# A change to a kernel

A Trainium2 kernel in Tile for eight cores. Each change is traced through the code before it is run; then its result is given, and at the end why.

## The inputs

From the reference program:

~~~python
D_MODEL = 2048
BATCH = 1
SEQ = 256
DEPTH = 1
CHUNK = 64
N_MEM = 256
POOL_WINDOWS = (2, 4, 8, 16)
POOL_GROUPS = len(POOL_WINDOWS)
POOL_WIDTH = D_MODEL
POOL_GROUP_DIM = POOL_WIDTH // POOL_GROUPS
SSD_EXPAND = 2
SSD_INNER = SSD_EXPAND * D_MODEL
SSD_HEAD_DIM = 64
SSD_HEADS = SSD_INNER // SSD_HEAD_DIM
SSD_GROUPS = 8
SSD_STATE = 128
SSD_CONV = 4
SSD_CONV_DIM = SSD_INNER + 2 * SSD_GROUPS * SSD_STATE
N_BRANCH = 2
IN_COLS = POOL_WIDTH + SSD_INNER + SSD_CONV_DIM + SSD_HEADS + N_BRANCH * D_MODEL
X_HEADS = 4
X_HEAD_DIM = 128
X_WIDTH = X_HEADS * X_HEAD_DIM
D_FF = 5632
EPS = 1e-6
kernel_name = "hybrid_pool_ssd_macaron_sandwich_block"
~~~

The reference program's inputs, by name, type and shape, before any split over the cores:

~~~text
x: bfloat16 [1, 256, 2048]
mem: bfloat16 [1, 256, 2048]
ffn1_pre_g: bfloat16 [1, 2048]
ffn1_w1: bfloat16 [1, 2048, 5632]
ffn1_w3: bfloat16 [1, 2048, 5632]
ffn1_w2: bfloat16 [1, 5632, 2048]
ffn1_post_g: bfloat16 [1, 2048]
mix_pre_g: bfloat16 [1, 2048]
w_in: bfloat16 [1, 2048, 16448]
b_gate: bfloat16 [1, 4096]
pool_w: bfloat16 [1, 4, 512, 512]
pool_scale: bfloat16 [1, 2048]
w_pool_out: bfloat16 [1, 2048, 2048]
conv_w: bfloat16 [1, 4, 6144]
conv_b: bfloat16 [1, 6144]
dt_bias: bfloat16 [1, 64]
a_log: bfloat16 [1, 64]
d_skip: bfloat16 [1, 64]
ssd_norm_g: bfloat16 [1, 4096]
w_ssd_out: bfloat16 [1, 4096, 2048]
w_mix_out: bfloat16 [1, 2048, 2048]
mix_post_g: bfloat16 [1, 2048]
xattn_pre_g: bfloat16 [1, 2048]
mem_norm_g: bfloat16 [1, 2048]
w_q: bfloat16 [1, 2048, 512]
w_k: bfloat16 [1, 2048, 512]
w_v: bfloat16 [1, 2048, 512]
w_xo: bfloat16 [1, 512, 2048]
xattn_post_g: bfloat16 [1, 2048]
ffn2_pre_g: bfloat16 [1, 2048]
ffn2_w1: bfloat16 [1, 2048, 5632]
ffn2_w3: bfloat16 [1, 2048, 5632]
ffn2_w2: bfloat16 [1, 5632, 2048]
ffn2_post_g: bfloat16 [1, 2048]
~~~

## The kernel

This version passes the check below. Parts that the changes do not touch are left out, as marked.

~~~python
import numpy as np
import ml_dtypes
import concourse.bass as bass
from concourse import mybir
BF = mybir.dt.bfloat16
F32 = mybir.dt.float32
H = mybir.dt.float16
I32 = mybir.dt.int32
ALU = mybir.AluOpType
ACT = mybir.ActivationFunctionType
AX = mybir.AxisListType
GROUPS = [list(range(8))]
ALL = ("core_a", "core_b", "hbm")
EPS = 1e-6
D = 2048
# ... lines 16 to 21 left out
def input_shard_spec():
    return {
# ... lines 24 to 27 left out
        "ffn2_w1": (None, None, ALL),
        "ffn2_w3": (None, None, ALL),
        "ffn2_w2": (None, ALL, None),
        "pool_w": (None, ("core_a", "core_b"), "hbm", None),
# ... lines 32 to 42 left out
def _consts():
    i = np.arange(128)
    ident = np.eye(128)
    upper = (i[:, None] <= i[None, :]).astype(np.float32)
    strict = (i[:, None] > i[None, :]).astype(np.float32)
    ones = np.ones((128, 128))
    sel = (i[:, None] % 16 == np.arange(16)[None, :]).astype(np.float32)
    c = np.concatenate([ident, upper, strict, ones, ones / D, ones / 512.0, sel], axis=1)
    return c.astype(np.float16)
def _pool_table():
    t = np.arange(256)
    out = np.zeros((8, 128, 3, 128), np.float32)
    for pid in range(8):
        w = (2, 4, 8, 16)[pid // 2]
        lo = np.maximum(t + 1 - w, 0)
        cnt = (t + 1 - lo).astype(np.float32)
        s = np.arange(256)
        m = ((s[:, None] <= t[None, :]) & (s[:, None] >= lo[None, :])) / cnt[None, :]
        m = m - np.eye(256)
# ... lines 62 to 64 left out
    return out.reshape(8 * 128, 3 * 128).astype(np.float16)
def kernel(tc, ins, outs):
    with tc.sbuf_pool(name="sb", bufs=1) as sb, tc.psum_pool(name="pp", bufs=8) as pp:
        Kernel(tc, ins, outs, sb, pp).build()
class Order:
    def __init__(self):
        self.now, self.tasks, self.events, self.pending = 0.0, [], {}, []
    def add(self, rank, gen):
        self.tasks.append([rank, gen, self.now, None])
    def fire(self, name, delay):
        self.pending.append((name, delay))
    def run(self):
        while self.tasks:
            def usable(t):
                return max(t[2], self.events.get(t[3], 1e9) if t[3] else 0.0)
            ready = [t for t in self.tasks if usable(t) <= self.now]
            if not ready:
                self.now = min(usable(t) for t in self.tasks)
                assert self.now < 1e8, [t[3] for t in self.tasks]
# ... lines 84 to 93 left out
                r = (0.0, 0.0)
            self.now += r[0]
            t[2] = self.now + r[1]
            for n, d in self.pending:
                self.events[n] = self.now + d
            self.pending = []
class Kernel:
# ... lines 101 to 107 stand in the diff
        full = 512 if dtype == F32 else 1024
        t = self.pp.tile([128, full], dtype, name=name, tag="ps")
        v = t[0:shape[0], 0:n]
        if len(shape) == 3:
            v = v.rearrange("p (a b) -> p a b", a=shape[1])
        return v
    def big(self, name, dtype=H):
        return self.sb.tile([128, 2048], dtype, name=name, tag="big4", bufs=BIG)
    def wt(self, name):
        return self.sb.tile([128, 8320], BF, name=name, tag="wt", bufs=NWT)
    def t2k(self, name, dtype=F32):
        n = 512 if dtype == F32 else 1024
        return self.sb.tile([128, n], dtype, name=name, tag="t2k", bufs=5)
    def t1k(self, name, dtype=H):
        n = 256 if dtype == F32 else 512
        return self.sb.tile([128, n], dtype, name=name, tag="t1k", bufs=7)
    def mm(self, out, lhsT, rhs, start, stop, after=None):
        r = self.nc.tensor.matmul(out, lhsT, rhs, start=start, stop=stop, skip_group_check=True)
        if after is not None:
            self.tc.add_manual_dep(
# ... lines 128 to 153 stand in the diff
            for o, i in pairs:
                n += cc.remote_dma_broadcast_einops(o, i, remote_sem=r, repeat=repeat, rearrange=rearrange, sizes=sizes)
            cc.wait_inc(r, n, acquire=[o for o, _ in pairs])
    def setup(self):
        nc, sb, ins = self.nc, self.sb, self.ins
        pg = nc.gpsimd.partition_id()
        ctab = nc.inline_tensor(_consts(), name="ctab")
# ... lines 161 to 167 left out
        self.identB = sb.tile([128, 128], BF, name="identB")
        nc.vector.tensor_copy(self.identB[:], self.ident)
        self.selB = sb.tile([128, 16], BF, name="selB")
        nc.vector.tensor_copy(self.selB[:], self.sel)
        self.onesDB = sb.tile([128, 128], BF, name="onesDB")
        nc.vector.tensor_copy(self.onesDB[:], self.onesD)
        self.ones512B = sb.tile([128, 128], BF, name="ones512B")
        nc.vector.tensor_copy(self.ones512B[:], self.ones512)
        self.gT = sb.tile([128, 8, 16], F32, name="gT")
        names = ["ffn1_pre_g", "ffn1_post_g", "mix_pre_g", "mix_post_g", "xattn_pre_g", "xattn_post_g", "ffn2_pre_g", "ffn2_post_g"]
        self.g = {nme: self.gT[:, v, :] for v, nme in enumerate(names)}
        row0 = sb.tile([16, 128], BF, name="row0", tag="t256", bufs=3)
        nc.scalar.dma_start(row0[:], ins[names[0]][0, :].rearrange("(k p) -> k p", p=128))
        p0 = self.ps([128, 16], BF, "gps0")
        nc.tensor.transpose(p0, row0[:], self.identB[0:16, 0:16])
        nc.vector.tensor_copy(self.gT[:, 0, :], p0)
        rows = sb.tile([128, 128], BF, name="rows", tag="t256", bufs=3)
        for v, nme in enumerate(names):
            if v:
                nc.gpsimd.dma_start(rows[(v - 1) * 16:v * 16, :], ins[nme][0, :].rearrange("(k p) -> k p", p=128))
        rows2 = sb.tile([128, 128], BF, name="rows2", tag="t256", bufs=3)
        nc.gpsimd.memset(rows2[:], 0.0)
        memg = sb.tile([128, 16], BF, name="memg")
        nc.gpsimd.dma_start(memg[:], ins["mem_norm_g"][0, :].rearrange("(p k) -> p k", p=128))
        self.memg = sb.tile([128, 16], F32, name="memgf")
        cw = ins["conv_w"][0]
# ... lines 194 to 198 left out
        nc.gpsimd.dma_start(rows2[40:44, :], ins["ssd_norm_g"][0, :].rearrange("(k p) -> k p", p=128))
        nc.gpsimd.dma_start(rows2[44:48, :], ins["pool_scale"][0, :].rearrange("(k p) -> k p", p=128))
        bt = sb.tile([64, 128], BF, name="biasR")
        nc.gpsimd.memset(bt[:], 0.0)
        cb, bg = ins["conv_b"], ins["b_gate"]
        for r, src in ((0, cb[:, bass.ds(pg * 512, 512)]), (4, cb[:, bass.ds(4096 + pg * 128, 128)]),
# ... lines 205 to 207 left out
            nc.gpsimd.dma_start(bt[r:r + v.shape[0], :], v)
        hv = sb.tile([128, 3, 8], BF, name="hv")
        for i, nme in enumerate(("dt_bias", "a_log", "d_skip")):
            nc.gpsimd.dma_start(hv[:, i, :], ins[nme][0, :].partition_broadcast(128))
        self.Mp = sb.tile([128, 3, 128], H, name="Mp")
        nc.gpsimd.dma_start(self.Mp[:].rearrange("p a b -> p (a b)"), ptab[bass.ds(pg * 128, 128), :])
        xo = sb.tile([32, 2048], BF, name="xo", tag="big4", bufs=BIG)
        for h in range(2):
            nc.gpsimd.dma_start(xo[h * 16:(h + 1) * 16, :], ins["x"][0, bass.ds(h * 128 + pg * 16, 16), :])
        self.memgb = memg
        self.pre = rows, rows2, bt, hv, xo
    def setup2(self):
        nc, sb = self.nc, self.sb
        rows, rows2, bt, hv, xo = self.pre
        p1 = self.ps([128, 112], BF, "gps")
# ... lines 223 to 225 left out
        p2 = self.ps([128, 128], BF, "gps2")
# ... lines 227 to 231 left out
        for nme in ("ffn1_post_g", "ffn2_post_g"):
            nc.vector.tensor_scalar(self.g[nme], self.g[nme], 0.5, None, ALU.mult)
        nc.vector.tensor_scalar(bt[0:32, :], bt[0:32, :], 0.5, None, ALU.mult)
# ... lines 235 to 238 left out
        nc.vector.tensor_scalar(self.negA[:], self.negA[:], -1.0, None, ALU.mult)
        self.hD = sb.tile([128, 8], F32, name="hD")
        nc.vector.tensor_scalar(self.hD[:], hv[:, 2, :], 1.0, None, ALU.mult)
        self.diag = sb.tile([128, 24, 128], BF, name="diag")
        for j in range(4):
            for i in range(6):
                col = 16 + j * 4 + i if i < 4 else (32 + j if i == 4 else 36 + j)
                nc.vector.tensor_scalar(self.diag[:, j * 6 + i, :], self.identB[:], self.vT[:, col:col + 1], 0.5, ALU.mult, ALU.mult)
        p3 = self.ps([128, 16, 32], BF, "xops")
# ... lines 248 to 250 left out
        for h in range(2):
            t = sb.tile([128, 16, 16], F32, name=f"hT{h}")
            nc.vector.tensor_copy(t[:], p3[:, :, h * 16:(h + 1) * 16])
            self.hT.append(t)
    def row_stats(self, src, name):
        xt = src
        sq = self.big(name + "sq", BF)
        ss = self.sb.tile([128, 2], F32, name=name + "ss", tag="ss2", bufs=3)
        self.nc.scalar.activation(sq[:], xt, ACT.Square, accum_out=ss[:, 0:1])
        return ss
    def row_scale(self, src, ss, name):
        self.rsqrt(ss[:, 1:2], ss[:, 0:1], 1.0 / D)
        xn = self.big(name + "n")
        self.nc.vector.tensor_scalar(xn[:], src, ss[:, 1:2], None, ALU.mult)
        return xn
    def row_flip(self, xn, dst, gain, name, cs=range(4), strided=False):
        nc = self.nc
        for c in cs:
            p = self.ps([128, 4, 128], H, name + "T")
            for k in range(4):
                kk = c * 4 + k
                nc.tensor.transpose(p[:, k, :], xn[:].rearrange("t (p k) -> t k p", k=16)[:, kk, :] if strided
                                    else xn[:, kk * 128:(kk + 1) * 128], self.ident)
            if c % 2 == 0:
                nc.vector.tensor_tensor(dst[:, c * 4:c * 4 + 4, :], p, self.bc(gain[:, c * 4:c * 4 + 4], 2, 128), ALU.mult)
            else:
                for k in range(4):
                    kk = c * 4 + k
                    nc.scalar.activation(dst[:, kk, :], p[:, k, :], ACT.Copy, scale=gain[:, kk:kk + 1])
    def load_w13(self, w1, w3, gs=(0, 1, 2)):
        if 0 in gs:
            self.wgs.append([])
        for g in gs:
            if g == 2:
                continue
            t = self.wt(f"wg{g}")[:, 0:8192].rearrange("p (k n) -> p k n", k=16)
            for k in range(0, 16, 4):
                for i, w in enumerate((w1, w3)):
                    self.load(t[:, k:k + 4, i * 256:(i + 1) * 256],
                              w[0, k * 128:(k + 4) * 128, g * 256:(g + 1) * 256].rearrange("(k p) n -> p k n", p=128))
            self.wgs[-1].append(t)
        if 2 not in gs:
            return
        t = self.wt("wg2")[:, 0:6144].rearrange("p (k n) -> p k n", k=16)
        for k in (slice(0, 8), slice(8, 16)):
            r1, r3 = (w[0].rearrange("(k p) n -> p k n", p=128)[:, k, :] for w in (w1, w3))
            self.load(t[:, k, 0:192], r1[:, :, 512:704])
            self.load(t[:, k, 192:384], r3[:, :, 512:704])
        self.wgs[-1].append(t)
    def load_w2(self, w2):
        ts = [self.wt(f"w2{i}")[:, 0:6144].rearrange("p (k n) -> p k n", k=3) for i in range(2)]
        for k in range(5):
            self.load(ts[k // 3][:, k % 3, :], w2[0, k * 128:(k + 1) * 128, :])
        self.load(ts[1][0:64, 2, :], w2[0, 640:704, :])
        self.w2s.append([ts[k // 3][:, k % 3, :] if k < 5 else ts[1][0:64, 2, :] for k in range(6)])
# ... lines 306 to 308 left out
    def gate_pair(self, a, b, hid):
        nc = self.nc
        shape = list(a.shape)
        n = int(np.prod(shape[1:]))
        th = self.t1k("th", F32)[0:shape[0], 0:n]
        if len(shape) == 3:
            th = th.rearrange("p (a b) -> p a b", a=shape[1])
        nc.scalar.activation(th, a, ACT.Tanh, scale=0.5)
        nc.vector.scalar_tensor_tensor(th, th, 1.0, a, ALU.add, ALU.mult)
        nc.vector.scalar_tensor_tensor(hid, th, 0.5, b, ALU.mult, ALU.mult)
    def tail_pair(self, a, hid4, hid5):
        nc = self.nc
        n = a[0].shape[1]
# ... lines 322 to 328 left out
    def up_both(self, xT, g):
        hid = self.hid1
        if g < 2:
            accs = [self.ps([128, 2, 256], name=f"acc{j}") for j in range(2)]
            first = [None, None]
            for k in range(KT):
                for j in range(2):
                    for i in range(2):
                        r = self.mm(accs[j][:, i, :], self.wcol(g, k, j, i), xT[:, k, :], start=(k == 0 and i == 0),
                                    stop=(k == KT - 1), after=first[j])
# ... lines 339 to 342 left out
        a = [self.ps([128, 256], name=f"acc{j}") for j in range(3)]
# ... lines 344 to 347 left out
    def ffn_up(self, h, u):
        hid = self.hid2[:, :, h * 128:(h + 1) * 128]
        for g in range(3):
            acc = self.ps([128, 4, 128], name="acc")
# ... lines 352 to 360 left out
    def down(self, h, lhs, ws, name, dtype=H, scale=1.0):
        f = self.big(name, dtype)
        n = len(ws)
        for cg in range(4):
            p = self.ps([128, 512], name=name + "ps")
            for k, w in enumerate(ws):
                q = w.shape[0]
                self.mm(p, lhs[0:q, k, :], w[:, cg * 512:(cg + 1) * 512], start=(k == 0), stop=(k == n - 1))
            if cg % 2 == 0:
                self.nc.vector.tensor_scalar(f[:, cg * 512:(cg + 1) * 512], p, scale, None, ALU.mult)
            else:
                self.nc.scalar.activation(f[:, cg * 512:(cg + 1) * 512], p, ACT.Copy, scale=scale)
# ... lines 373 to 379 stand in the diff
    def ush(u, k):
        return u[:].rearrange("p (r k t) -> p r k t", r=8, k=16)[:, :, k, :]
    def reduce_tokens(self, h, dtype=H):
        rv = self.rv[h]
        sel = self.sel if dtype == H else self.selB[:]
        p = self.ps([128, 16, 16], name="fT")
        for k in range(KT):
            self.mm(p[:, k, :], rv[:, k * 128:(k + 1) * 128], sel, start=True, stop=True)
        return p
    def meansq(self, sq):
        p = self.ps([128, 16], name="ssq")
        for k in range(KT):
            self.mm(p, self.onesDB[:], sq[:, k, :], start=(k == 0), stop=(k == KT - 1))
        return p
    def rsqrt(self, out, in_, scale=1.0):
        v = self.nc.vector
        n = int(np.prod(out.shape[1:]))
        x = self.sb.tile([128, 128], F32, name="nx", tag="nx", bufs=1)[0:out.shape[0], 0:n]
        q = self.sb.tile([128, 128], F32, name="nq", tag="nq", bufs=1)[0:out.shape[0], 0:n]
        v.tensor_scalar(x, in_, scale, EPS, ALU.mult, ALU.add)
        v.tensor_scalar(out.bitcast(I32), x.bitcast(I32), -0.5, 1597463007.0, ALU.mult, ALU.add)
        for _ in range(2):
            v.tensor_tensor(q, out, out, ALU.mult)
            v.scalar_tensor_tensor(q, q, -0.5, x, ALU.mult, ALU.mult)
            v.scalar_tensor_tensor(out, q, 1.5, out, ALU.add, ALU.mult)
    def rstd(self, p, eps, n=16):
        r = self.sb.tile([128, 16], F32, name="rstd", tag="rstd", bufs=4)
        self.rsqrt(r[:, 0:n], p)
        return r
    def bnd_tile(self, name, dtype=F32):
        return self.sb.tile([128, 16, 16], dtype, name=name, tag="bf" if dtype == F32 else "bb", bufs=3)
    def post_norm(self, p, h, gpost):
        nc = self.nc
        sq = self.bnd_tile("sq", BF)
        nc.scalar.activation(sq[:], p, ACT.Square)
        fg = self.bnd_tile("fg")
        nc.vector.tensor_tensor(fg[:], p, self.bc(gpost, 2, 16), ALU.mult)
        yield 0.42, 1.0
        r = self.rstd(self.meansq(sq), EPS)
        nc.vector.tensor_tensor(fg[:], fg[:], self.bc(r[:], 1, 16), ALU.mult)
        nc.vector.tensor_tensor(self.hT[h][:], self.hT[h][:], fg[:], ALU.add)
    def pre_norm(self, h, gpre, dtype=H):
        nc = self.nc
        sq = self.bnd_tile("sq2", BF)
        nc.scalar.activation(sq[:], self.hT[h][:], ACT.Square)
        hg = self.bnd_tile("hg")
        nc.vector.tensor_tensor(hg[:], self.hT[h][:], self.bc(gpre, 2, 16), ALU.mult)
        yield 0.42, 3.6
        r = self.rstd(self.meansq(sq), EPS)
        u = self.bnd_tile("u", dtype)
        nc.vector.tensor_tensor(u[:], hg[:], self.bc(r[:], 1, 16), ALU.mult)
# ... lines 431 to 437 stand in the diff
        yield f"rs{h}"
        p = self.reduce_tokens(h)
        yield from self.post_norm(p, h, self.g["ffn1_post_g"])
        yield from self.pre_norm(h, self.g["mix_pre_g"])
        self.gather_u(h)
        yield 0.42, 0.0
    def load_kv(self, part):
        ins = self.ins
        if part == 0:
            t = self.wt("kvw")
            self.memr = t[:, 4096:6144]
            self.load(self.memr, ins["mem"][0])
            self.wkv = [t[:, i * 2048:(i + 1) * 2048].rearrange("p (k n) -> p k n", k=16) for i in range(2)]
            return
        for i, nme in enumerate(("w_k", "w_v")):
            self.load(self.wkv[i], ins[nme][0].rearrange("(p k) n -> p k n", p=128))
    def memory_norm(self):
        self.mt = self.big("memT")
        ss = self.row_stats(self.memr, "mem")
        self.memn = self.row_scale(self.memr, ss, "mem")
    def memory_kv(self, part):
        nc, sb = self.nc, self.sb
        mv = self.mt[:].rearrange("p (k t) -> p k t", k=16)
        for c in () if part else range(2):
            self.row_flip(self.memn, mv, self.memg, "mem", (2 * c, 2 * c + 1), True)
            yield 0.55, 0.0
        if not part:
            return
        kv = sb.tile([128, 2, 128], H, name="kv")
        for i in range(2):
            wv = self.wkv[i]
            p = self.ps([128, 128], name="kvps")
            for k in range(KT):
                if i == 0:
                    self.mm(p, wv[:, k, :], mv[:, k, :], start=(k == 0), stop=(k == KT - 1))
                else:
                    self.mm(p, mv[:, k, :], wv[:, k, :], start=(k == 0), stop=(k == KT - 1))
            nc.vector.tensor_copy(kv[:, i, :], p)
# ... lines 476 to 503 stand in the diff
        self.load(self.pw[:], ins["pool_w"][0, 0].rearrange("(k p) n -> p k n", p=128))
        m1, m2 = self.wt("m1"), self.wt("m2")
        wp = m1[:, 0:4096].rearrange("p (k n) -> p k n", k=16)
# ... lines 507 to 516 stand in the diff
            self.load(self.wmix[k], ins["w_mix_out"][0, k * 128:(k + 1) * 128, :])
    def silu(self, acc, dst, n, half):
        nc = self.nc
        th = self.t2k("th2")[:, 0:n * 128].rearrange("p (a b) -> p a b", a=n)
        nc.scalar.activation(th, acc, ACT.Tanh, scale=half)
        nc.vector.scalar_tensor_tensor(dst, th, 1.0, acc, ALU.add, ALU.mult)
    def cols(self, name, h, n, w, o, bias=None):
        u = self.us[h]
        p = self.ps([128, n, 128], name=name)
        self.acc[name] = p
        for i in range(n):
            if bias is not None:
                self.bias_mm(p[:, i, :], bias + i)
            for k in range(KT):
                self.mm(p[:, i, :], w[:, k, o + i * 128:o + (i + 1) * 128], self.ush(u, k),
                        start=(bias is None and k == 0), stop=(k == KT - 1))
            if i < n - 1:
                yield 1.06, 0.0
    def proj(self, h):
        nc, sb, st, order = self.nc, self.sb, self.st[h], self.order
        u = self.us[h]
        xb = sb.tile([128, 6, 131], H, name=f"xb{h}", tag="xb", bufs=2)
        if h == 0:
            nc.gpsimd.memset(xb[:, :, 0:3], 0.0)
# ... lines 541 to 546 stand in the diff
        nc.vector.tensor_copy(uc[:].rearrange("p (k r t) -> p r k t", k=16, r=8),
                              u[:].rearrange("p (r k t) -> p r k t", r=8, k=16))
        order.fire(f"bc{h}", 0.6)
        yield 1.06, 0.0
        p = self.ps([128, 264], name="pdt")
        for k in range(KT):
            self.mm(p, uc[:, k * 128:(k + 1) * 128], self.wbc[:, k, 256:520], start=(k == 0), stop=(k == KT - 1))
        pN = sb.tile([128, 256], H, name=f"pN{h}", tag="pN", bufs=2)
        dt = sb.tile([128, 4, 8], F32, name=f"dt{h}", tag="dt", bufs=2)
        nc.vector.tensor_tensor(dt[:, 0, :], p[:, 256:264], self.dtb, ALU.add)
# ... lines 557 to 559 left out
        nc.vector.scalar_tensor_tensor(dt[:, 0, :], dt[:, 0, :], 0.0, dt[:, 1, :], ALU.max, ALU.add)
        nc.vector.tensor_tensor(dt[:, 2, :], dt[:, 0, :], self.negA[:], ALU.mult)
        nc.scalar.copy(pN[:], p[:, 0:256])
        ua = self.t2k("ua", H)
        uav = ua[:].rearrange("p (a b) -> p a b", a=8)
        for r in range(8):
            nc.vector.tensor_scalar(uav[:, r, :], self.U, dt[:, 2, r:r + 1], None, ALU.mult)
        ab = sb.tile([128, 8], H, name="ab", tag="ab", bufs=2)
        nc.vector.tensor_copy(ab[:], dt[:, 2, :])
# ... lines 569 to 579 stand in the diff
        st["zs"] = zs
        order.fire(f"z{h}", 1.5)
        yield 1.06, 0.0
    def proj_gates(self, h):
        yield from self.cols("gt", h, 4, self.wga, 0, bias=32)
        tg = self.t2k("tg")
        self.nc.scalar.activation(tg[:], self.acc["gt"].rearrange("p a b -> p (a b)"), ACT.Tanh, scale=0.5)
        self.st[h]["tg"] = tg
        self.order.fire(f"g{h}", 1.0)
        yield 1.06, 0.0
    def pool(self, h):
        nc, st = self.nc, self.st
        yield f"dt{h}"
        p = self.ps([128, 2, 128], name="poolps")
# ... lines 594 to 601 left out
        nc.scalar.copy(pT[:], p)
        yield 0.2, 0.6
        q = self.ps([128, 4, 128], name="mixps")
        for j in range(4):
            for i in range(2):
                self.mm(q[:, j, :], self.pw[:, i, j * 128:(j + 1) * 128], pT[:, i, :], start=(i == 0), stop=(i == 1))
        mx = self.t1k("mx")
        mxv = mx[:].rearrange("p (a b) -> p a b", a=4)
# ... lines 610 to 616 stand in the diff
    def ssd(self, h):
        nc, sb, st = self.nc, self.sb, self.st
        s = st[h]
        sT = sb.tile([128, 6, 128], H, name=f"sT{h}", tag="sT", bufs=2)
        s["sT"] = sT
        s["w"] = []
        def conv(i0, n):
            cv = self.ps([128, n, 128], name="cv")
# ... lines 625 to 630 left out
        def decay(srcs, cb, name):
            e = self.t2k(name, H)
            ev = e[:].rearrange("p (a b) -> p a b", a=8)
            for b in range(2):
                p = self.ps([128, 4, 128], name=name + "ps")
# ... lines 636 to 638 left out
            nc.vector.tensor_tensor(ev, ev, self.bc(cb, 1, 8), ALU.mult)
            return ev
        yield f"bc{h}"
        conv(4, 2)
        yield 0.66, 1.2
        p = self.ps([128, 128], name="cb")
        self.mm(p, sT[:, 4, :], sT[:, 5, :], start=True, stop=True)
        cbm = sb.tile([128, 128], H, name="cbm", tag="t256", bufs=3)
        nc.vector.tensor_tensor(cbm[:], p, self.mask, ALU.mult)
        if h == 1:
            p = self.ps([128, 128], name="cb2")
# ... lines 650 to 655 left out
        s["w"].append((h, decay(lambda b: [(self.Mst, uav[:, b * 4:(b + 1) * 4, :])], cbm[:], "ed")))
        yield 0.53, 0.0
        if h == 1:
            a0 = st[0]["ab"]
            s["w"].append((0, decay(lambda b: [(self.Mst, self.bc(a0[:, b * 4:(b + 1) * 4], 2, 128)),
                                               (self.ones, uav[:, b * 4:(b + 1) * 4, :])], cb2[:], "eo")))
            yield 1.06, 0.0
        yield f"xs{h}"
        conv(0, 4)
        yield 1.3, 1.7
        xp = self.ps([128, 512], H, name="xN")
# ... lines 667 to 670 left out
        nc.vector.tensor_tensor(X[:].rearrange("p (a b) -> p a b", a=8), xv, self.bc(dt[:, 0, :], 2, 64), ALU.mult)
        xD = self.t1k("xD")
        nc.vector.tensor_tensor(xD[:].rearrange("p (a b) -> p a b", a=8), xv, self.bc(self.hD[:], 2, 64), ALU.mult)
        s["X"] = X
        yield 0.27, 1.6
        y = self.ps([128, 4, 128], name="yT")
        first = None
        for i in range(4):
            r = self.mm(y[:, i, :], xD[:, i * 128:(i + 1) * 128], self.ident, start=(i == 0), stop=False, after=first)
            first = first or r
        for n, (src, wv) in enumerate(s["w"]):
            X = st[src]["X"]
            for r in range(8):
                o = (r % 2) * 64
                self.mm(y[o:o + 64, r // 2, :], X[:, r * 64:(r + 1) * 64], wv[:, r, :], start=False,
                        stop=(n == len(s["w"]) - 1), after=first)
# ... lines 687 to 689 left out
        nc.vector.scalar_tensor_tensor(yg[:], y.rearrange("p a b -> p (a b)"), 0.5, s["zs"][:], ALU.mult, ALU.mult)
        sq = self.t1k("ysq", BF)
        nc.scalar.activation(sq[:], yg[:], ACT.Square)
        yield 0.0, 1.4
        p = self.ps([128, 128], name="yss")
        for i in range(4):
            self.mm(p, self.ones512B[:], sq[:, i * 128:(i + 1) * 128], start=(i == 0), stop=(i == 3))
        rs = sb.tile([128, 128], F32, name="yrs", tag="yrs", bufs=1)
        self.rsqrt(rs[:], p)
        yn = self.t1k("yn")
        for i in range(4):
            c = slice(i * 128, (i + 1) * 128)
            nc.vector.scalar_tensor_tensor(yn[:, c], yg[:, c], self.ng[:, i:i + 1], rs[:], ALU.mult, ALU.mult)
# ... lines 703 to 715 stand in the diff
            nc.vector.tensor_tensor(v[:, :, 0, :], v[:, :, 0, :], v[:, :, 1, :], ALU.add)
        yield 0.0, 1.3
        ya = self.ps([128, 2, 128], name="ya")
        for c in range(2):
            cc = slice(c * 128, (c + 1) * 128)
            for k in range(KT):
                g, i = k // 4, k % 4
                rv = s["rp"][i // 2][:].rearrange("p (r k t) -> p r k t", r=8, k=2)[:, 2 * g, i % 2, :]
                self.mm(ya[:, c, :], self.wp[:, k, cc], rv, start=(k == 0), stop=(k == KT - 1))
# ... lines 725 to 727 left out
        nc.vector.scalar_tensor_tensor(ma[:], s["tg"][:, 0:256], 1.0, ya.rearrange("p a b -> p (a b)"), ALU.add, ALU.mult)
        yield f"ry{h}"
        yb = self.ps([128, 2, 128], name="yb")
        m = sb.tile([128, 2, 128], H, name="m", tag="m", bufs=1)
        mb = self.t1k("mb", F32)
        for c in range(2):
            cc = slice(c * 128, (c + 1) * 128)
            n = 0
            for i in range(4):
                for r in range(8):
                    rv = s["ry"][i // 2][:].rearrange("p (r k t) -> p r k t", r=8, k=2)[:, r, i % 2, :]
                    self.mm(yb[:, c, :], self.ws[:, r * 4 + i, cc], rv, start=(n == 0), stop=(n == 31))
                    n += 1
            nc.vector.scalar_tensor_tensor(mb[:, cc], s["tg"][:, 256 + c * 128:384 + c * 128], 1.0, yb[:, c, :], ALU.add, ALU.mult)
            nc.vector.tensor_tensor(m[:, c, :], ma[:, cc], mb[:, cc], ALU.add)
            yield 2.12, (0.7 if c else 0.0)
        yield from self.down(h, m, self.wmix, f"mp{h}", scale=0.5)
    def load_xattn(self):
# ... lines 746 to 753 stand in the diff
            self.load(self.wxo[hd], ins["w_xo"][0, hd * 128:(hd + 1) * 128, :])
    def chain2(self, h):
        nc, sb = self.nc, self.sb
        yield f"m{h}"
        yield f"rs{h}"
        p = self.reduce_tokens(h)
# ... lines 760 to 765 stand in the diff
            for k in range(KT):
                self.mm(p[:, hd, :], self.wq[:, k, hd * 128:(hd + 1) * 128], u[:, k, :], start=(k == 0), stop=(k == KT - 1))
        qT = sb.tile([128, 4, 32], H, name="qT", tag="qT", bufs=1)
        nc.vector.memset(qT[:], 0.0)
        nc.vector.tensor_copy(qT[:, :, 0:16], p)
        yield 1.7, 0.5
        sc = self.ps([128, 256], name="sc")
        for hd in range(4):
            self.mm(sc[hd * 32:(hd + 1) * 32, :].rearrange("p (a m) -> p a m", a=2), qT[:, hd, :],
                    self.kva[:, 2 * hd:2 * hd + 2, 0, :], start=True, stop=True)
        st = sb.tile([128, 4], F32, name="sst", tag="sst", bufs=2)
        scale = 1.0 / float(np.sqrt(128.0))
        nc.vector.reduce_max(st[:, 0:1], sc, axis=AX.X)
        nc.vector.tensor_scalar(st[:, 1:2], st[:, 0:1], -scale, None, ALU.mult)
        ex = self.t1k("ex", F32)
        nc.scalar.activation(ex[:], sc, ACT.Exp, bias=st[:, 1:2], scale=scale, accum_out=st[:, 2:3])
        nc.vector.reciprocal(st[:, 3:4], st[:, 2:3])
        pr = sb.tile([128, 256], H, name="pr", tag="pr", bufs=1)
        nc.vector.tensor_scalar(pr[:], ex[:], st[:, 3:4], None, ALU.mult)
        yield 0.2, 2.0
        tp = self.ps([128, 2, 128], H, name="prT")
# ... lines 787 to 791 left out
        op = self.ps([128, 4, 16], name="ops")
        for hd in range(4):
            for a in range(2):
                self.mm(op[:, hd, :], self.kva[:, 2 * hd + a, 1, :], pT[:, a, hd * 32:hd * 32 + 16], start=(a == 0), stop=(a == 1))
# ... lines 796 to 798 left out
        ap = self.ps([128, 16, 16], name="ap")
# ... lines 800 to 804 left out
        yield from self.pre_norm(h, self.g["ffn2_pre_g"], BF)
        self.gather_u(h, BF)
        self.order.fire(f"v{h}", 2.6 + AGLAT)
        yield 0.42, 0.0
    def chain3(self, h):
        nc, sb = self.nc, self.sb
        yield f"f{h}"
        yield f"rs{h}"
        p = self.reduce_tokens(h, BF)
        yield from self.post_norm(p, h, self.g["ffn2_post_g"])
        yield 0.42, 2.6
        hb = self.bnd_tile("hb", BF)
        nc.vector.tensor_copy(hb[:], self.hT[h][:])
        o = sb.tile([16, 2048], BF, name="orow", tag="big4", bufs=BIG)
        for c in range(2):
            p = self.ps([16, 8, 128], BF, name="op")
            for k in range(8):
                nc.tensor.transpose(p[:, k, :], hb[:, c * 8 + k, :], self.identB[:])
            if c == 0:
                nc.vector.tensor_copy(o[:, 0:1024], p.rearrange("p a b -> p (a b)"))
# ... lines 825 to 831 stand in the diff
        E = mybir.EngineType
        self.st, self.us, self.u, self.rv, self.acc = [{}, {}], [None] * 2, [None] * 2, [None] * 2, {}
        self.order = Order()
        with self.tc.manual_schedule(engines={E.PE, E.Activation, E.DVE}):
            self.order.add(9, self.main())
            for h in range(2):
                self.order.add(h, self.chain1(h))
                self.order.add(2 + 2 * h, self.ssd(h))
                self.order.add(3 + 2 * h, self.pool(h))
                self.order.add(6 + h, self.mixer_tail(h))
# ... lines 842 to 847 stand in the diff
        yield 0.0, 0.0
    def main(self):
        ins = self.ins
        xs = self.wt("xs")
        xTt = xs[:, 0:4096].bitcast(H).rearrange("p (k t) -> p k t", k=16)
# ... lines 853 to 903 stand in the diff
~~~

## The check

Each version is built for the chip and then run in the instruction-level simulator with its race detector on. The run must end, and the outputs must be finite and agree with the reference within bounds. A version can fail by a data race, a semaphore race, a deadlock, NaN or inf, wrong values, a read of memory that it has not written, or a refusal by the build. The simulator fills memory that was never written with NaN and refuses most reads of bytes that still belong to an earlier tile. Tile gives a tile its slot at its first write; tiles of one tag take their slots in the order in which the code first writes them, while other ready work may be reordered; a deadlock over slots is found when the kernel is built. The race detector takes semaphore waits and drains, with what follows from them, as order. Queue order serves between TensorE's matmuls and transposes, except in the row-tile case below; on another engine it does not order a compute instruction's write after an earlier compute instruction's read, whatever the distance. It also counts as data races, when nothing orders them, two engines on one PSUM bank and 32-partition quadrant, reads included; two matmuls from different row tiles of one tiling mode into one bank and quadrant; and two Pool instructions in which different Q7 cores both read or both write the same 16 partitions, the cores being counted from each operand's start partition. A wait on an engine's compute instruction covers its earlier compute instructions. Most reads of SBUF or PSUM bytes last written under another tensor's name are refused, padding included.

## Change 1, to the kernel above

~~~diff
--- before.py
+++ after.py
@@ -101,7 +101,8 @@
     def __init__(self, tc, ins, outs, sb, pp):
         self.tc, self.nc, self.sb, self.pp = tc, tc.nc, sb, pp
         self.ins, self.outs = ins, outs
-        self.loads = []
+        self.loads, self.defer, self.pace, self.lastpe = [], None, False, None
+        self.todo, self.windows, self.dma = [], [], 0.0
         self.wgs, self.w2s = [], []
     def ps(self, shape, dtype=F32, name="ps"):
         n = int(np.prod(shape[1:]))
@@ -128,26 +129,59 @@
                 r.ins, after.ins.name,
                 mybir.DependencyInfo(mybir.DependencyClass.NoSync, mybir.DependencyReason.DATA),
                 reason="bank start first")
+        self.lastpe = r
         return r
     def bias_mm(self, out, row):
         self.mm(out, self.biasR[:], self.ident[0:64, row:row + 1].to_broadcast([64, 128]), start=True, stop=False)
-    def load(self, out, in_, depth=4):
+    def load(self, out, in_, depth=3):
+        if self.defer is not None:
+            self.defer.append((out, in_))
+            return
         d = self.nc.sync.dma_start(out, in_)
+        dep = mybir.DependencyInfo(mybir.DependencyClass.Sync, mybir.DependencyReason.DATA)
         if len(self.loads) >= depth:
-            self.tc.add_manual_dep(
-                d.ins, self.loads[-depth].ins.name,
-                mybir.DependencyInfo(mybir.DependencyClass.Sync, mybir.DependencyReason.DATA),
-                reason="bounded load backlog")
+            self.tc.add_manual_dep(d.ins, self.loads[-depth].ins.name, dep, reason="bounded load backlog")
+        if self.pace and self.lastpe is not None:
+            self.tc.add_manual_dep(d.ins, self.lastpe.ins.name, dep, reason="load paced by PE")
         self.loads.append(d)
-        return d
+    def queue(self, name, after, fn, *args):
+        self.defer = []
+        fn(*args)
+        self.todo.append((name, after, self.defer))
+        self.defer = None
+    def loader(self):
+        o = self.order
+        for name, after, items in self.todo:
+            if after:
+                yield after
+            for out, in_ in items:
+                while True:
+                    hold = [b for a, b in self.windows if a <= o.now < b]
+                    if hold:
+                        yield 0.0, max(hold) - o.now + 0.01
+                    elif self.dma - o.now > 2.4:
+                        yield 0.0, self.dma - o.now - 2.3
+                    else:
+                        break
+                row = out.shape[-1] * 2
+                n = int(np.prod(out.shape)) * 2 // row
+                self.dma = max(self.dma, o.now + 1.7) + n * max(22.75, row * 0.0475) / 16e3
+                self.load(out, in_)
+                yield 0.0, 0.0
+            o.fire(f"ld_{name}", self.dma - o.now + 1.0)
+            yield 0.0, 0.0
     @staticmethod
     def bc(ap, axis, n):
         u = ap.unsqueeze(axis)
         shape = list(u.shape)
         shape[axis] = n
         return u.to_broadcast(shape)
-    def send(self, pairs, stream, repeat=None, rearrange=None, sizes=None):
+    def send(self, pairs, stream, repeat=None, rearrange=None, sizes=None, at=1.0):
         tc = self.tc
+        t = self.order.now + at
+        size = 1.5 * len(pairs)
+        self.windows.append((self.order.now, t + size - 0.5))
+        self.dma = max(self.dma, t + 0.3) + size
         with tc.collective(replica_groups=GROUPS, shared_outs=[o for o, _ in pairs], sems=1, stream=stream) as cc:
             (r,) = cc.sems
             n = 0
@@ -373,7 +407,7 @@
             if cg < 3:
                 yield n * 0.27, 0.0
         self.rv[h] = rv = self.big(f"rv{h}", dtype)
-        self.send([(rv[:], f[:])], f"s{h}", rearrange="R (S t) f -> S (R t) f", sizes={"t": 16})
+        self.send([(rv[:], f[:])], f"s{h}", rearrange="R (S t) f -> S (R t) f", sizes={"t": 16}, at=n * 0.27 + 0.8)
         self.order.fire(f"rs{h}", RSLAT)
         yield n * 0.27, 0.0
     @staticmethod
@@ -431,7 +465,7 @@
         self.u[h] = u
     def gather_u(self, h, dtype=H):
         ua = self.big(f"ua{h}", dtype)
-        self.send([(ua[:].rearrange("p (r k t) -> p r k t", r=8, k=16), self.u[h][:])], f"s{h}", repeat="R p k t -> S p R k t")
+        self.send([(ua[:].rearrange("p (r k t) -> p r k t", r=8, k=16), self.u[h][:])], f"s{h}", repeat="R p k t -> S p R k t", at=3.0)
         self.us[h] = ua
         self.order.fire(f"u{h}", 2.6 + AGLAT)
     def chain1(self, h):
@@ -476,28 +510,32 @@
             if i == 0:
                 yield 1.06, 0.0
         self.kva = sb.tile([128, 8, 2, 128], H, name="kva")
-        self.send([(self.kva[:], kv[:])], "kv", repeat="R p a m -> S p R a m")
+        self.send([(self.kva[:], kv[:])], "kv", repeat="R p a m -> S p R a m", at=1.5)
         yield 1.06, 0.0
-    def load_win(self):
-        ps = self.nc.sync.partition_id()
+    def load_win(self, name):
+        ps = self.psync
         rows = self.ins["w_in"][0].rearrange("(k p) n -> p k n", p=128)
         def view(t, n):
             return t[:, 0:16 * n].rearrange("p (k n) -> p k n", k=16)
         def part(t, o, base, n, step):
             for k in range(0, 16, step):
                 self.load(t[:, k:k + step, o:o + n], rows[:, k:k + step, bass.ds(base + ps * n, n)])
-        self.wbc = view(self.wt("wbc"), 520)
-        part(self.wbc, 0, 10240, 128, 16)
-        part(self.wbc, 128, 11264, 128, 16)
-        self.wxs = view(self.wt("wxs"), 512)
-        part(self.wxs, 0, 6144, 512, 4)
-        part(self.wbc, 256, 0, 256, 8)
-        part(self.wbc, 512, 12288, 8, 16)
-        self.wz = view(self.wt("wz"), 512)
-        part(self.wz, 0, 2048, 512, 4)
-        self.wga = view(self.wt("wga"), 512)
-        part(self.wga, 0, 12352, 256, 8)
-        part(self.wga, 256, 14400, 256, 8)
+        if name == "bc":
+            self.wbc = view(self.wt("wbc"), 520)
+            part(self.wbc, 0, 10240, 128, 4)
+            part(self.wbc, 128, 11264, 128, 4)
+            part(self.wbc, 256, 0, 256, 4)
+            part(self.wbc, 512, 12288, 8, 16)
+        elif name == "xs":
+            self.wxs = view(self.wt("wxs"), 512)
+            part(self.wxs, 0, 6144, 512, 2)
+        elif name == "z":
+            self.wz = view(self.wt("wz"), 512)
+            part(self.wz, 0, 2048, 512, 2)
+        else:
+            self.wga = view(self.wt("wga"), 512)
+            part(self.wga, 0, 12352, 256, 4)
+            part(self.wga, 256, 14400, 256, 4)
     def load_mix(self):
         sb, ins = self.sb, self.ins
         self.pw = sb.tile([128, 2, 512], BF, name="pw")
@@ -507,10 +545,10 @@
         ws = m2[:, 0:8192].rearrange("p (k n) -> p k n", k=32)
         vp = ins["w_pool_out"][0].rearrange("(k p) n -> p k n", p=128)
         vs = ins["w_ssd_out"][0].rearrange("(k p) n -> p k n", p=128)
-        for k in range(0, 16, 8):
-            self.load(wp[:, k:k + 8, :], vp[:, k:k + 8, :])
-        for k in range(0, 32, 8):
-            self.load(ws[:, k:k + 8, :], vs[:, k:k + 8, :])
+        for k in range(0, 16, 4):
+            self.load(wp[:, k:k + 4, :], vp[:, k:k + 4, :])
+        for k in range(0, 32, 4):
+            self.load(ws[:, k:k + 4, :], vs[:, k:k + 4, :])
         self.wp, self.ws = wp, ws
         self.wmix = [m1[:, 4096 + k * 2048:4096 + (k + 1) * 2048] for k in range(2)]
         for k in range(2):
@@ -541,6 +579,7 @@
         else:
             nc.scalar.copy(xb[:, :, 0:3], self.st[0]["xb"][:, :, 128:131])
         st["xb"] = xb
+        yield "ld_bc"
         yield from self.cols("bc", h, 2, self.wbc, 0)
         nc.scalar.copy(xb[:, 4:6, 3:131], self.acc["bc"])
         uc = self.big(f"uc{h}")
@@ -569,11 +608,13 @@
         st["pN"], st["dt"], st["uav"], st["ab"] = pN, dt, uav, ab
         order.fire(f"dt{h}", 5.0)
         yield 2.2, 0.0
+        yield "ld_xs"
         yield from self.cols("xs", h, 4, self.wxs, 0)
         nc.scalar.copy(xb[:, 0:2, 3:131], self.acc["xs"][:, 0:2, :])
         nc.vector.tensor_copy(xb[:, 2:4, 3:131], self.acc["xs"][:, 2:4, :])
         order.fire(f"xs{h}", 0.7)
         yield 1.06, 0.0
+        yield "ld_z"
         yield from self.cols("z", h, 4, self.wz, 0)
         zs = self.t1k("zs")
         self.silu(self.acc["z"], zs[:].rearrange("p (a b) -> p a b", a=4), 4, 0.5)
@@ -610,7 +651,7 @@
         nc.vector.tensor_tensor(mxv, q, self.bc(self.pscale, 2, 128), ALU.mult)
         rp = [self.big(f"rp{h}{i}") for i in range(2)]
         self.send([(rp[i][:].rearrange("p (r k t) -> p r k t", r=8, k=2), mxv[:, 2 * i:2 * i + 2, :]) for i in range(2)],
-                  f"s{h}", repeat="R p k t -> S p R k t")
+                  f"s{h}", repeat="R p k t -> S p R k t", at=1.3)
         st[h]["rp"] = rp
         self.order.fire(f"rp{h}", 0.9 + AG2LAT)
         yield 0.53, 0.0
@@ -703,13 +744,14 @@
         ynv = yn[:].rearrange("p (a b) -> p a b", a=4)
         rs_ = [self.big(f"ry{h}{i}") for i in range(2)]
         self.send([(rs_[i][:].rearrange("p (r k t) -> p r k t", r=8, k=2), ynv[:, 2 * i:2 * i + 2, :]) for i in range(2)],
-                  f"s{h}", repeat="R p k t -> S p R k t")
+                  f"s{h}", repeat="R p k t -> S p R k t", at=3.6)
         s["ry"] = rs_
         self.order.fire(f"ry{h}", 3.3 + AG2LAT)
         yield 0.27, 0.0
     def mix_out(self, h):
         nc, sb, st = self.nc, self.sb, self.st
         s = st[h]
+        yield "ld_mix"
         yield f"rp{h}"
         for i in range(2):
             v = s["rp"][i][:].rearrange("p (g r x) -> p g r x", g=4, r=2)
@@ -746,8 +788,8 @@
         ins = self.ins
         self.wq = self.wt("wq")[:, 0:8192].rearrange("p (k n) -> p k n", k=16)
         v = ins["w_q"][0].rearrange("(k p) n -> p k n", p=128)
-        for c in range(0, 16, 4):
-            self.load(self.wq[:, c:c + 4, :], v[:, c:c + 4, :])
+        for c in range(0, 16, 2):
+            self.load(self.wq[:, c:c + 2, :], v[:, c:c + 2, :])
         t = self.wt("wxo")
         self.wxo = [t[:, hd * 2048:(hd + 1) * 2048] for hd in range(4)]
         for hd in range(4):
@@ -760,6 +802,7 @@
         yield from self.post_norm(p, h, self.g["mix_post_g"])
         yield from self.pre_norm(h, self.g["xattn_pre_g"])
         yield 0.42, 2.7
+        yield "ld_xa"
         u = self.u[h]
         p = self.ps([128, 4, 16], name="qps")
         for hd in range(4):
@@ -825,7 +868,7 @@
             else:
                 nc.scalar.copy(o[:, 1024:2048], p.rearrange("p a b -> p (a b)"))
         oa = self.big(f"oa{h}", BF)
-        self.send([(oa[:], o[:])], f"s{h}", repeat="R t f -> S (R t) f")
+        self.send([(oa[:], o[:])], f"s{h}", repeat="R t f -> S (R t) f", at=2.0)
         nc.sync.dma_start(self.outs[0][0, h * 128:(h + 1) * 128, :], oa[:])
         yield 1.0, 0.0
     def build(self):
@@ -842,6 +885,7 @@
                 self.order.add(h, self.chain2(h))
                 self.order.add(h, self.chain3(h))
             self.order.run()
+        print("order", self.order.now, {k: round(v, 1) for k, v in self.order.events.items()})
     def mixer_tail(self, h):
         yield from self.mix_out(h)
         self.order.fire(f"m{h}", 0.0)
@@ -853,51 +897,83 @@
         xr = [xs[:, 4096 + h * 2048:4096 + (h + 1) * 2048] for h in range(2)]
         for h in range(2):
             self.nc.sync.dma_start(xr[h], ins["x"][0, h * 128:(h + 1) * 128, :])
+        self.psync = self.nc.sync.partition_id()
         warm = self.big("warm", BF)
         self.nc.vector.memset(warm[:, 0:512], 0.0)
         wp = self.ps([128, 512], name="warmps")
-        for _ in range(24):
+        for _ in range(14):
             self.mm(wp, warm[:, 0:128], warm[:, 0:512], start=True, stop=True)
         self.setup()
         g = self.g
-        ss = [self.row_stats(xr[h], f"x{h}") for h in range(2)]
+        nc = self.nc
+        ss = self.sb.tile([128, 6], F32, name="xss")
+        sq = self.big("xsq", BF)
+        nc.scalar.activation(sq[:], xr[0], ACT.Square, accum_out=ss[:, 0:1])
+        sq2 = self.big("xsq2", BF)
+        nc.vector.scalar_tensor_tensor(sq2[:, 0:1024], xr[1][:, 0:1024], 1.0, xr[1][:, 0:1024], ALU.mult, ALU.mult,
+                                       accum_out=ss[:, 1:2])
+        nc.scalar.activation(sq2[:, 1024:2048], xr[1][:, 1024:2048], ACT.Square, accum_out=ss[:, 2:3])
+        nc.vector.tensor_tensor(ss[:, 1:2], ss[:, 1:2], ss[:, 2:3], ALU.add)
+        self.rsqrt(ss[:, 4:6], ss[:, 0:2], 1.0 / D)
         xn = []
         for h in range(2):
-            xn.append(self.row_scale(xr[h], ss[h], f"x{h}"))
-        for h in range(2):
-            self.row_flip(xn[h], xTt[:, :, h * 128:(h + 1) * 128], g["ffn1_pre_g"], f"x{h}")
+            xn.append(self.big(f"xn{h}"))
+            nc.vector.tensor_scalar(xn[h][:], xr[h], ss[:, 4 + h:5 + h], None, ALU.mult)
+        for c in range(4):
+            for h in range(2):
+                self.row_flip(xn[h], xTt[:, :, h * 128:(h + 1) * 128], g["ffn1_pre_g"], f"x{h}", (c,))
         self.load_w13(ins["ffn1_w1"], ins["ffn1_w3"])
         self.load_kv(0)
         self.load_w2(ins["ffn1_w2"])
-        self.load_kv(1)
-        self.load_win()
-        self.load_mix()
-        self.load_w13(ins["ffn2_w1"], ins["ffn2_w3"], (0,))
-        self.load_xattn()
+        self.queue("kv", None, self.load_kv, 1)
+        self.queue("bc", "up0", self.load_win, "bc")
+        self.queue("xs", "up1", self.load_win, "xs")
+        self.queue("z", "up2", self.load_win, "z")
+        self.queue("ga", "up2", self.load_win, "ga")
+        self.queue("mix", "dn1", self.load_mix)
+        self.queue("fa", "kvd", self.load_w13, ins["ffn2_w1"], ins["ffn2_w3"], (0,))
+        self.queue("xa", "xs1", self.load_xattn)
+        self.queue("fb", "z1", self.load_w13, ins["ffn2_w1"], ins["ffn2_w3"], (1,))
+        self.queue("fc", "g1", self.load_w13, ins["ffn2_w1"], ins["ffn2_w3"], (2,))
+        self.queue("w2", "m1", self.load_w2, ins["ffn2_w2"])
+        self.dma = 19.0
+        self.pace = True
+        self.order.add(-1, self.loader())
         self.hid1 = self.sb.tile([128, 6, 256], H, name="hid", tag="hid", bufs=1)
         self.wg = self.wgs[0]
         self.up_both(xTt, 0)
+        self.order.fire("up0", 0.0)
+        yield 8.4, 0.0
         self.up_both(xTt, 1)
+        self.order.fire("up1", 0.0)
+        yield 8.4, 0.0
         self.setup2()
         self.memory_norm()
         self.up_both(xTt, 2)
-        yield 25.0, 1.0
+        self.order.fire("up2", 0.0)
+        yield 6.3, 1.5
         self.w2 = self.w2s[0]
         for h in range(2):
             yield from self.down(h, self.hid1[:, :, h * 128:(h + 1) * 128], self.w2, f"f{h}")
+            self.order.fire(f"dn{h}", 0.0)
+            if h:
+                yield "ld_kv"
             yield from self.memory_kv(h)
-        self.load_w13(ins["ffn2_w1"], ins["ffn2_w3"], (1, 2))
-        self.load_w2(ins["ffn2_w2"])
+        self.order.fire("kvd", 0.0)
+        yield 0.0, 0.0
         for h in range(2):
             yield f"u{h}"
             yield from self.proj(h)
+            yield "ld_ga"
             yield from self.proj_gates(h)
         self.wg, self.w2 = self.wgs[1], self.w2s[1]
         self.hid2 = self.sb.tile([128, 6, 256], BF, name="hid2", tag="hid", bufs=1)
         for h in range(2):
             yield f"v{h}"
+            yield "ld_fc"
             yield from self.ffn_up(h, self.us[h])
             yield 0.0, 1.0
+            yield "ld_w2"
             yield from self.down(h, self.hid2[:, :, h * 128:(h + 1) * 128], self.w2, f"f{h}", BF)
             self.order.fire(f"f{h}", 0.0)
             yield 0.0, 0.0
~~~

### Trace

1. Hunks in order.
 - `__init__`: new lists `todo`, `windows`, and fields `defer`, `pace`, `lastpe`, `dma`.
 - `mm`/`load`: `lastpe` is recorded; depth goes 4 to 3; `load` may defer, and may add a Sync edge to `lastpe`.
 - `queue`/`loader`: new. Load functions run early with their DMAs stored; a rank -1 task emits them later.
 - `send` and its callers: `at` feeds `windows` and `dma`, which are Python numbers only.
 - `load_win`, `load_mix`, `load_xattn`: smaller pieces; `load_win` is split by name and uses `self.psync`.
 - `proj`, `mix_out`, `chain2`: new `ld_bc`, `ld_xs`, `ld_z`, `ld_mix`, `ld_xa` waits.
 - `build`: a print.
 - `main`: 14 warm matmuls, new `xss`, `xsq`, `xsq2`, `xn` code, queue calls, more yields, and `ld_kv`, `ld_ga`, `ld_fc`, `ld_w2` waits.

2. Split loads: do the pieces still cover the tiles? `wbc`: columns 0:128, 128:256 and 256:512 in steps k=0,4,8,12, and 512:520 in one piece. `wxs` and `wz`: k=0,2,...,14. `wga`: two halves, k=0,4,8,12. `wp` k=0..12, `ws` k=0..28, `wq` c=0..14. All bytes are covered.

3. New statistics. `ss` column 0 is written by ScalarE, column 1 by VectorE's `accum_out`, column 2 by ScalarE, then `ss[:, 1:2]` becomes the sum. `rsqrt(ss[:, 4:6], ss[:, 0:2], 1.0 / D)` reads only written columns, with n=2. Column 3 is never read. Both inputs of the `scalar_tensor_tensor` are the same bf16 slice at partition 0, so quadrants agree, and the accumulator is fp32. Whether that accumulator sums with these ops, the Trainium skill does not say; it remains a small doubt about values. `xsq2` is written in disjoint halves. The flips cover c=0..3 for h=0,1, so `xTt` is complete.

4. Slots of tag `wt`: can a load need a slot whose readers follow its own consumer? NWT is in left-out lines. The sequence is xs, wg0, wg1, wg2, kvw, w20, w21 (7 tiles), then wbc after `up0` (wg0 is done), wxs after `up1` (wg1), wz and wga after `up2` (xs, wg2), m1 and m2 after `dn1` (w20, w21), wg0 after `kvd` (kvw), wq and wxo after `xs1` (wbc, wxs), wg1 after `z1` (wz), wg2 after `g1` (wga), w2 pair after `m1` (m1, m2). With seven slots each load finds a slot whose last matmul is already traced. A pacing edge names an earlier matmul, so it closes no cycle by itself.

5. Events: is every `ld_*` reachable? The queue order is kv, bc, xs, z, ga, mix, fa, xa, fb, fc, w2. `ld_kv` has no prerequisite. bc, xs, z, ga and mix depend on up0, up1, up2 and dn1, all fired before main waits on `ld_bc`. `m1` needs `ld_mix` only. No circular wait appears.

6. Deferred tiles: which readers run without a wait on their load? `wkv`: `yield "ld_kv"` precedes `memory_kv(1)`. wbc, wxs, wz, wga: each has its own yield. wp, ws, wmix: `yield "ld_mix"` in `mix_out`. wq, wxo: `ld_xa`. FFN2: `ld_fc`, which follows fa and fb in the loader, and `ld_w2`. One more tile is filled by `load_mix`: `self.load(self.pw[:], ins["pool_w"]...)`. Its reader is in `pool`: `self.mm(q[:, j, :], self.pw[:, i, j * 128:(j + 1) * 128], pT[:, i, :], ...)`. `pool` starts with `yield f"dt{h}"`, and the diff adds no `ld_mix` there; it touches only the later `send`. Formerly `self.load_mix()` ran in main's first step, so the write was always traced first.

7. Does `Order` time still place the pw load before pool(0)? Main's clock: up0 to 8.4, up1 to 16.8, up2 to about 24.6, down(0) 4 x 1.62 to about 31.1, memory_kv(0) 1.1, down(1) to about 38.7, kv to about 40.8. Loader clock, from `self.dma = 19.0`: kv is 2 pieces of 2048 x 22.75 / 16e3 = 2.9, ending near 24.8. bc: 8 x 0.73 + 4 x 0.78 + 2.9 = about 11.8. xs, z and ga: 8 x 0.78 = 6.2 each. The sum puts ga's end near 55 even with no sends. A piece is emitted at most 2.4 ahead of `dma`, so pw cannot be emitted before about 53.

8. Sends push that later. The f0 send near 29.5 holds the loader to about 32.9, the f1 send near 37 to about 40.5, the kv send near 40 to about 42.3, and each `gather_u` holds about 4 (`at=3.0`, size 1.5). Each costs roughly 2 to 4, so pw is emitted around 62 to 68.

9. Pool(0): rs0 fires at 31.1 + RSLAT; norms take about 6; u0 fires at 2.6 + AGLAT later; cols bc 2.1, pdt 2.2, dt0 delay 5.0, then about 1 to the mix matmul. That is about 50 + RSLAT + AGLAT. The wait for `ld_bc` can push it later, since the sends hold the bc pieces too. The two constants are left out; the new `at` values put rs about 2.4 + 1.5 plus a completion of about 2 after its step starts, which is the fixed cost the Trainium skill's DMA page gives, so both are probably a few microseconds each. Pool(0) then likely reads pw before the write is traced. Only larger latencies, about 15 or more together, would hide it.

10. Consequence: `pw` has its own tag and one writer. A read traced before that DMA has no producer to wait on; the tile has no written bytes. Later reads by pool(1) do not mend it.

11. Remaining places: the `ld_*` yields come with no open PSUM group in the printed lines. BIG is left out, so the `big4` total cannot be formed; `xss` adds 32 bytes a partition.

12. Weighing: the likeliest and earliest fault is the unguarded read of `pw` in `pool`, certain if the loader's clock trails dt0, which the numbers favour. The accumulator meaning and slot order come after. The forecast is a read of never-written memory.

Verdict before the run: it reads memory that it has not written, or goes out of bounds (chance of passing: 30 in 100).

### Result

The version read memory that it had not written, or went out of bounds.

~~~text
concourse.bass_interp.WorkerFailure: Worker process crashed during simulation: 1 (exit code 1), 2 (exit code 1), 3 (exit code 1), 4 (exit code 1), 5 (exit code 1), 6 (exit code 1), 7 (exit code 1), 8 (exit code 1)
Worker 1 raised RuntimeError: Attempt to read data for sbuf tensor pw_299 (id: 42) accessed memory that's uninitialized
(The other workers' errors are in this exception's `raised`, and on stderr.)
~~~

## Trying a fix

Steps 6 and 10 found it: the message's tensor `pw_299` (id 42) is the tile `pw`, read by `pool`'s `mixps` matmuls before the deferred `load_mix` emits its DMA. All 8 workers fail. The reader needs an event fired after that load; a separate early queue entry avoids waiting for all mix weights.

~~~diff
--- before.py
+++ after.py
@@ -537,8 +537,10 @@
             part(self.wga, 0, 12352, 256, 4)
             part(self.wga, 256, 14400, 256, 4)
-    def load_mix(self):
+    def load_pw(self):
         sb, ins = self.sb, self.ins
         self.pw = sb.tile([128, 2, 512], BF, name="pw")
         self.load(self.pw[:], ins["pool_w"][0, 0].rearrange("(k p) n -> p k n", p=128))
+    def load_mix(self):
+        ins = self.ins
         m1, m2 = self.wt("m1"), self.wt("m2")
         wp = m1[:, 0:4096].rearrange("p (k n) -> p k n", k=16)
@@ -632,4 +634,5 @@
         nc, st = self.nc, self.st
         yield f"dt{h}"
+        yield "ld_pw"
         p = self.ps([128, 2, 128], name="poolps")
         for i in range(2):
@@ -928,4 +931,5 @@
         self.queue("kv", None, self.load_kv, 1)
         self.queue("bc", "up0", self.load_win, "bc")
+        self.queue("pw", None, self.load_pw)
         self.queue("xs", "up1", self.load_win, "xs")
         self.queue("z", "up2", self.load_win, "z")
~~~

`ld_pw` fires only after the `pw` DMA is emitted, so both `pool` tasks trace their reads after the write. The loader reaches it after `bc` and needs nothing from `pool`, so no circular wait arises. The tile keeps its own tag and adds no bytes. The one moved piece shifts later loader times slightly. What remains is a second fault hidden by the crash, such as the new statistics; that keeps the forecast moderate. Chance of passing: 66 in 100.

The patched version passed the check.

The run confirms that tracing `pool`'s read after the `pw` load removes the fault, and that nothing behind it fails this check; the patched version was not run on a chip. The patch cures the fault by giving the reader its missing order. It gives up a little of the change: `pw` leaves the mix batch for its own early entry. A `yield "ld_mix"` in `pool` is another place, not run.

## Why change 1 failed

Tile draws a dependency only between accesses already traced, as its tracking of access history implies: a read traced before the load has no writer to wait for. Before the change, `self.load_mix()` ran in `main` before its first yield, so the write was always traced ahead of `pool`. On a chip nothing would hold the matmul for the load, so it would multiply whatever bytes the slot held: harm, not run.

The trace in hindsight. The forecast was right, by the real cause. Steps 6 and 10 decided it.

Step 5 holds: bc waits on up0, xs on up1, z and ga on up2, and mix on dn1, and `main` fires all four before it waits on `ld_bc`. Its "`m1` needs `ld_mix` only" is loose, since `mix_out` also yields on `rp{h}` and `ry{h}`; in the printed lines the loads behind those stand earlier in the queue, so no circular wait follows.

Steps 7 to 9 are estimates. Step 7 uses printed numbers, while the time of the read in step 9 rests on the unseen RSLAT and AGLAT; the result settles only that the read came first. Step 4 rested on the unseen NWT; reaching simulation settles that the build found no slot deadlock. The accumulator doubt of step 3 is not settled by the first message, but the patched version keeps those lines and passed, so they did not push its outputs out of bounds.

To carry over. When a load function is deferred into a queue, list every tile it fills and check that each reader is traced after its load, through that queue entry's event or through another event that can only fire later, as `ld_fc` covers `fa` and `fb`. Include a small tile read by a different task than the others.
